# A change to a kernel

A Trainium2 kernel in Tile for eight cores. Each change is traced through the code before it is run; then its result is given, and at the end why.

## The inputs

From the reference program:

~~~python
D_MODEL = 1024
BATCH = 1
SEQ = 512
DEPTH = 2
N_MIXERS = 2
N_A_LAYERS = (DEPTH + 1) // 2
N_B_LAYERS = DEPTH // 2
RMS_EPS = 1e-6
NEG_INF = -1e30
A_GROUPS = ((128, 1), (512, 4), (2048, 16))
A_N_GROUPS = len(A_GROUPS)
A_HEADS = 16
A_HEAD_DIM = D_MODEL // A_HEADS
A_WIDTH = A_HEADS * A_HEAD_DIM
A_IN_WIDTH = A_N_GROUPS * 3 * A_WIDTH
ROPE_THETA = 10000.0
B_HEADS = 4
B_KEY_DIM = D_MODEL // 2 // B_HEADS
B_VAL_DIM = D_MODEL // B_HEADS
B_QK_WIDTH = B_HEADS * B_KEY_DIM
B_V_WIDTH = B_HEADS * B_VAL_DIM
B_GATE_RANK = 16
B_GATE_TAU = 16.0
B_CHUNK = 64
B_IN_WIDTH = 2 * B_QK_WIDTH + 2 * B_V_WIDTH + 2 * B_GATE_RANK
FFN_HIDDEN = -(-8 * D_MODEL // (3 * 256)) * 256
kernel_name = "hybrid_dilated_attn_gla_encoder"
_drawn_inputs = setup_float32
def setup_float32(seed: int = 0) -> dict:
    key = jax.random.key(0)
    ks = jax.random.split(key, 16)
    def nrm(k, shape, scale):
        return jax.random.normal(k, shape, jnp.float32) * scale
    return {
        "x": nrm(ks[0], (BATCH, SEQ, D_MODEL), 1.0),
        "attn_norm": 1.0 + nrm(ks[1], (DEPTH, D_MODEL), 0.02),
        "ffn_norm": 1.0 + nrm(ks[2], (DEPTH, D_MODEL), 0.02),
        "a_w_in": nrm(ks[3], (N_A_LAYERS, D_MODEL, A_IN_WIDTH), D_MODEL ** -0.5),
        "a_q_norm": 1.0 + nrm(ks[4], (N_A_LAYERS, A_N_GROUPS, A_HEAD_DIM), 0.02),
        "a_k_norm": 1.0 + nrm(ks[5], (N_A_LAYERS, A_N_GROUPS, A_HEAD_DIM), 0.02),
        "a_w_out": nrm(ks[6], (N_A_LAYERS, A_WIDTH, D_MODEL), A_WIDTH ** -0.5),
        "b_w_in": nrm(ks[7], (N_B_LAYERS, D_MODEL, B_IN_WIDTH), D_MODEL ** -0.5),
        "b_w_gate_f": nrm(ks[8], (N_B_LAYERS, B_GATE_RANK, B_QK_WIDTH), B_GATE_RANK ** -0.5),
        "b_gate_bias_f": nrm(ks[9], (N_B_LAYERS, B_QK_WIDTH), 0.1),
        "b_w_gate_b": nrm(ks[10], (N_B_LAYERS, B_GATE_RANK, B_QK_WIDTH), B_GATE_RANK ** -0.5),
        "b_gate_bias_b": nrm(ks[11], (N_B_LAYERS, B_QK_WIDTH), 0.1),
        "b_out_norm": 1.0 + nrm(ks[12], (N_B_LAYERS, B_HEADS, B_VAL_DIM), 0.02),
        "b_w_out": nrm(ks[13], (N_B_LAYERS, B_V_WIDTH, D_MODEL), B_V_WIDTH ** -0.5),
        "ffn_w_gate_up": nrm(ks[14], (DEPTH, D_MODEL, 2 * FFN_HIDDEN), D_MODEL ** -0.5),
        "ffn_w_down": nrm(ks[15], (DEPTH, FFN_HIDDEN, D_MODEL), FFN_HIDDEN ** -0.5),
    }
def setup_float32(seed=0):
    import zlib
    import numpy as np
    out = dict(_drawn_inputs(seed))
    spreads = {}
    factors = {'a_q_norm': 8.0,
     'a_k_norm': 8.0,
     'b_gate_bias_f': 3.728,
     'b_gate_bias_b': 3.617,
     'b_out_norm': 5.823}
    for name, (base, spread) in spreads.items():
        noise = np.random.default_rng([zlib.crc32(name.encode()), seed]).standard_normal(out[name].shape)
        drawn = base * np.exp(spread * noise) if base else spread * noise
        out[name] = __import__('jax').numpy.asarray(drawn.astype(out[name].dtype))
    for name, factor in factors.items():
        out[name] = (out[name] * factor).astype(out[name].dtype)
    return out
def setup_inputs():
    return {k: jnp.asarray(v).astype(jnp.bfloat16) for k, v in setup_float32(0).items()}
~~~

## The kernel

This version passes the check below. Parts that the changes do not touch are left out, as marked.

~~~python
import math
from contextlib import ExitStack
import ml_dtypes
import numpy as np
from concourse import bass, mybir
BF = mybir.dt.bfloat16
F16 = mybir.dt.float16
F32 = mybir.dt.float32
I32 = mybir.dt.int32
U16 = mybir.dt.uint16
AF = mybir.ActivationFunctionType
OP = mybir.AluOpType
AX = mybir.AxisListType
GROUPS = [list(range(8))]
ALL = ("core_a", "core_b", "hbm")
EPS = 1e-6
H = 352
def input_shard_spec():
    return {
        "ffn_norm": (None, ALL),
        "a_w_out": (None, None, ALL),
        "b_w_gate_f": (None, None, ("core_a", "core_b")),
        "b_gate_bias_f": (None, ("core_a", "core_b")),
        "b_w_gate_b": (None, None, ("core_a", "core_b")),
        "b_gate_bias_b": (None, ("core_a", "core_b")),
        "b_out_norm": (None, ("core_a", "core_b"), "hbm"),
        "b_w_out": (None, None, ALL),
        "ffn_w_down": (None, None, ALL),
    }
def _constants():
# ... lines 31 to 35 left out
    c["cos"] = np.tile(np.cos(ang), (4, 1))
    c["sin"] = np.tile(np.sin(ang), (4, 1))
# ... lines 38 to 50 left out
    tok = 4 * (q % 32) + q // 32
# ... lines 52 to 72 left out
    sel = np.tile((s <= t).astype(np.uint16), (1, 2))
# ... lines 74 to 79 left out
def kernel(tc, ins, outs):
    nc = tc.nc
    out = outs[0]
    V, A, PE, SP = nc.vector, nc.scalar, nc.tensor, nc.sync
    mm = PE.matmul
# ... lines 85 to 90 left out
    with tc.sbuf_pool(name="w", bufs=1) as W, tc.sbuf_pool(name="tmp", bufs=3) as T, tc.psum_pool(name="ps", bufs=8) as P:
        pool_a = ExitStack()
        WA = pool_a.enter_context(tc.sbuf_pool(name="wa", bufs=1))
        def wt(shape, dt, name, tag=None):
            return W.tile(shape, dt, name=name, **({} if tag is None else {"tag": tag}))
        def ps(name, dt=F32):
            return P.tile([128, 512 if dt == F32 else 1024], dt, name=name, tag="ps")
        def tmp(shape, dt, name, bufs=None):
            if bufs is None:
                size = shape[1] * (4 if dt == F32 else 2)
                tag, bufs = {2048: ("t2048", 5), 1024: ("t1024", 14), 512: ("t512", 6)}.get(size, (name, 3))
                return T.tile(shape, dt, name=name, tag=tag, bufs=bufs)
            return T.tile(shape, dt, name=name, bufs=bufs)
        x = ins["x"][0]
        xt = [WA.tile([128, 1024], BF, name=f"xt{a}") for a in range(4)]
# ... lines 106 to 108 left out
        k5 = WA.tile([128, 1280], F16, name="k5")
# ... lines 110 to 112 left out
        A.dma_start(out=grow[0:8, :], in_=attn_norm[0].rearrange("(k p) -> k p", p=128))
        A.dma_start(out=k5[:, 0:128], in_=d5[:, 0:128])
# ... lines 115 to 121 left out
        K = {}
# ... lines 123 to 134 left out
        for n_, i in enumerate(order):
            wA[i] = WA.tile([128, 8, 128], BF, name=f"wA{i}")
# ... lines 137 to 139 left out
        k2 = WA.tile([128, 4, 512], BF, name="k2")
        SP.dma_start(out=k2[:], in_=d2[:, :].rearrange("p (a b) -> p a b", a=4))
        xo = WA.tile([128, 4, 128], BF, name="xo")
# ... lines 143 to 150 left out
        def ffn_tiles(l, pool):
            wo[l] = pool.tile([128, 8, 128], BF, name=f"wo{l}")
            wgu[l] = pool.tile([128, 8, 2, H], BF, name=f"wgu{l}")
            wd[l] = pool.tile([128, 3, 8, 128], BF, name=f"wd{l}")
        ffn_tiles(0, W)
        def load_ffn(l):
            SP.dma_start(out=wo[l][:], in_=ins["a_w_out" if l == 0 else "b_w_out"][0].rearrange("(k p) c -> p k c", p=128))
            gu = ins["ffn_w_gate_up"][l].rearrange("(k p) c -> p k c", p=128)
            for i in range(2):
                SP.dma_start(out=wgu[l][:, :, i, :], in_=gu[:, :, bass.ds(pid * H + i * 2816, H)])
            dn = ins["ffn_w_down"][l].rearrange("(r h) c -> h r c", r=8)
            for m in range(3):
                n = 128 if m < 2 else 96
                SP.dma_start(out=wd[l][0:n, m], in_=dn[128 * m:128 * m + n])
        load_ffn(0)
        bw = ins["b_w_in"][0].rearrange("(k p) c -> p k c", p=128)
        wq = wt([128, 8, 128], BF, "wq")
        wkv = wt([128, 8, 3, 128], BF, "wkv")
        wr = wt([128, 8, 128], BF, "wr")
        wz = wt([128, 8, 32], BF, "wz")
        other = pid + 1 - 2 * (pid % 2)
        SP.dma_start(out=wz[:], in_=bw[:, :, 3072:3104])
# ... lines 173 to 176 left out
        SP.dma_start(out=wkv[:, :, 2, :], in_=bw[:, :, bass.ds(other * 128 + 1024, 128)])
        wgb = wt([33, 256], BF, "wgb")
        nc.gpsimd.memset(wgb[:], 0.0)
        SP.dma_start(out=wgb[0:16, 0:128], in_=ins["b_w_gate_f"][0])
        SP.dma_start(out=wgb[16:32, 128:256], in_=ins["b_w_gate_b"][0])
        SP.dma_start(out=wgb[32:33, 0:128], in_=ins["b_gate_bias_f"][:, :])
        SP.dma_start(out=wgb[32:33, 128:256], in_=ins["b_gate_bias_b"][:, :])
        k3 = wt([128, 256], U16, "k3")
        SP.dma_start(out=k3[:], in_=d3[:, :])
        epst = wt([128, 2], F32, "epst")
        nc.gpsimd.memset(epst[:, 0:1], EPS)
        nc.gpsimd.memset(epst[:, 1:2], -0.5 * math.log(128.0))
        v0 = WA.tile([128, 5, 128], F16, name="v0")
# ... lines 190 to 193 left out
        def evac(o_, i_):
            ev_i[0] += 1
            if ev_i[0] % 2:
                A.activation(o_, i_, AF.Copy)
            else:
                V.tensor_copy(o_, i_)
        cur = {}
        def open_collective(dsts):
            cur["stack"] = ExitStack()
            cur["cc"] = cur["stack"].enter_context(tc.collective(replica_groups=GROUPS, shared_outs=dsts, sems=len(dsts)))
            cur["n"] = 0
        def gather(dst, src, pat):
            cc = cur["cc"]
            sem = cc.sems[cur["n"]]
            cur["n"] += 1
            inc = cc.remote_dma_broadcast_einops(dst, src, remote_sem=sem, **pat)
            cc.wait_inc(sem, inc, acquire=[dst])
        AG = dict(repeat="R p f -> S p R f")
        A2A = dict(rearrange="R p S f -> S p R f")
        ORDERED = tc.manual_schedule(engines={mybir.EngineType.PE, mybir.EngineType.DVE, mybir.EngineType.Activation})
        stack = ExitStack()
        stack.enter_context(ORDERED)
        A.preload_act_table_set("natural_log_exp_and_others")
        wu = tmp([128, 512], BF, "wu")
        V.memset(wu[:], 0.0)
        wup = ps("wup")
        for i in range(13):
            mm(wup[:], wu[:, 0:128], wu[:], start=True, stop=True)
        gcol = wt([128, 14], F32, "gcol")
        gcol2 = wt([128, 4], F32, "gcol2")
        hn = WA.tile([128, 8, 512], F16, name="hn")
        st = tmp([128, 12], F32, "st")
        junk = [tmp([128, 1024], BF, "junk") for _ in range(2)]
        xn = [tmp([128, 1024], F16, "xn") for _ in range(4)]
        def rstd(a):
            A.activation(st[:, 4 + a:6 + a], st[:, a:a + 2], AF.Ln, scale=1.0 / 1024, bias=epst[:, 0:1])
            A.activation(st[:, 8 + a:10 + a], st[:, 4 + a:6 + a], AF.Exp, scale=-0.5)
        V.tensor_tensor_reduce(junk[0][:], xt[0][:], xt[0][:], 1.0, 0.0, OP.mult, OP.add, st[:, 0:1])
        A.activation(junk[1][:], xt[1][:], AF.Square, accum_out=st[:, 1:2])
        rstd(0)
        A.activation(junk[1][:], xt[3][:], AF.Square, accum_out=st[:, 3:4])
        V.tensor_tensor_reduce(junk[0][:], xt[2][:], xt[2][:], 1.0, 0.0, OP.mult, OP.add, st[:, 2:3])
        rstd(2)
        gps = ps("gps", BF)
        PE.transpose(gps[:, 0:14], grow[0:14, :], ident[0:14, 0:14])
        tps = [ps("tp", F16) for _ in range(4)]
        def x_tr(a):
            V.tensor_scalar(xn[a][:], xt[a][:], st[:, 8 + a:9 + a], None, op0=OP.mult)
        x_tr(0)
        x_tr(1)
        V.tensor_copy(gcol[:], gps[:, 0:14])
        V.tensor_scalar(gcol[:, 8:11], gcol[:, 8:11], 0.125, None, op0=OP.mult)
        x_tr(2)
        x_tr(3)
# ... lines 248 to 252 left out
        for k in range(8):
            src = tps[k // 2][:, 512 * (k % 2):512 * (k % 2) + 512]
            if k % 2 == 0:
                A.activation(hn[:, k, :], src, AF.Copy, scale=gcol[:, k:k + 1])
            else:
                V.tensor_scalar(hn[:, k, :], src, gcol[:, k:k + 1], None, op0=OP.mult)
        qk = {}
        qps, u12 = {}, {}
        kpad = WA.tile([128, 640], F16, name="kpad")
        nc.gpsimd.memset(kpad[:, 0:64], 0.0)
        nc.gpsimd.memset(kpad[:, 576:640], 0.0)
        def qk_mm(i):
            qps[i] = qp = ps("qp")
            for k in range(8):
                mm(qp[:], wA[i][:, k, :], hn[:, k, :], start=(k == 0), stop=(k == 7))
        def qk_tab(i):
            g, w = divmod(i, 3)
            gi = 8 + 3 * w + g
            cg = tmp([128, 512], F16, "cg")
            sg = tmp([128, 512], F16, "sg")
            V.tensor_scalar(cg[:], K5["cos"], gcol[:, gi:gi + 1], None, op0=OP.mult)
            V.tensor_scalar(sg[:], K5["sin"], gcol[:, gi:gi + 1], None, op0=OP.mult)
            u12[i] = (cg, sg)
        def qk_a(i):
            sq = tmp([128, 512], BF, "sq")
            A.activation(sq[:], qps[i][:], AF.Square)
            u1 = tmp([128, 512], F16, "u1")
            u2 = tmp([128, 512], F16, "u2")
            cg, sg = u12[i]
            V.tensor_tensor(u1[:], qps[i][:], cg[:], op=OP.mult)
            V.tensor_tensor(u2[:], qps[i][:], sg[:], op=OP.mult)
            u12[i] = (sq, u1, u2)
        def qk_b(i):
            sq, u1, u2 = u12[i]
            msp = ps("msp")
            mm(msp[:], K["bd"], sq[:], start=True, stop=True)
            rp = ps("rp")
            mm(rp[:], ident16, u1[:], start=True, stop=False)
            mm(rp[:], K5["rot"], u2[:], start=False, stop=True)
            u12[i] = (msp, rp)
        def qk_c(i):
# ... lines 294 to 302 left out
            qf = WA.tile([128, 512], F16, name=f"qf{i}")
# ... lines 304 to 316 left out
        v12 = WA.tile([128, 4, 256], F16, name="v12")
        hnp = hn[:].rearrange("q k (j p) -> q k p j", p=4)
        def v12_tile(p):
            vp = ps("vp")
            for i in range(2):
                for k in range(8):
                    mm(vp[:, 128 * i:128 * i + 128], hnp[:, k, p, :], wA[5 + 3 * i][:, k, :], start=(k == 0), stop=(k == 7))
            return lambda: evac(v12[:, p, :], vp[:, 0:256])
        def v0_tile(u):
            lo, hi = max(0, 128 * u - 64), min(512, 128 * u + 64)
            po = 64 if u == 0 else 0
            vp = ps("vp")
            n = hi - lo
            for k in range(8):
                mm(vp[po:po + n, 0:128], hn[:, k, lo:hi], wA[2][:, k, :], start=(k == 0), stop=(k == 7))
            return lambda: evac(v0[po:po + n, u, :], vp[po:po + n, 0:128])
        ev = v12_tile(0)
# ... lines 334 to 340 left out
        U = [dict(c=u // 4, pp=u // 2 % 2, h=u % 2) for u in range(8)]
        def at_score(u):
            c, pp, h = u["c"], u["pp"], u["h"]
            hs = slice(64 * h, 64 * h + 64)
            u["sc"] = sc = ps("sc")
            for i in range(4):
                p, b = 2 * pp + i // 2, 2 * c + i % 2
                mm(sc[32 * i:32 * i + 32, 0:256], qs[0, 0][hs, p, 32 * b:32 * b + 32], kpad[hs, 128 * b:128 * b + 256],
                   start=True, stop=True, skip_group_check=True)
            for g in (1, 2):
                for i in range(2):
                    mm(sc[64 * i:64 * i + 64, 128 + 128 * g:256 + 128 * g], qs[g, 0][hs, 2 * pp + i, 64 * c:64 * c + 64],
                       qs[g, 1][hs, 2 * pp + i, :], start=True, stop=True, skip_group_check=True)
        def at_max(u):
            u["nm"] = nm = tmp([128, 4], F32, "nm")
            u["ng"] = ng = tmp([128, 512], F32, "ng")
            V.tensor_tensor_reduce(ng[:], u["sc"][:], k2[:, 2 * u["c"] + u["pp"], :], -1.0, 3e38, OP.add, OP.min, nm[:, 0:1])
        def at_exp(u):
            nm = u["nm"]
            u["pe"] = pe = tmp([128, 512], F16, "pe")
            A.activation(pe[:], u["ng"][:], AF.Exp, scale=-1.0, bias=nm[:, 0:1], accum_out=nm[:, 1:2])
        def at_diag(u):
            nm = u["nm"]
            V.reciprocal(nm[:, 2:3], nm[:, 1:2])
            u["dg"] = dg = tmp([128, 128], F16, "dg")
            V.tensor_scalar(dg[:], ident16, nm[:, 2:3], None, op0=OP.mult)
        def at_pt(u):
            u["pt"] = pt = ps("pt")
            for i in range(4):
                mm(pt[:, 128 * i:128 * i + 128], u["pe"][:, 128 * i:128 * i + 128], u["dg"][:], start=True, stop=True)
            u["pts"] = pts = tmp([128, 512], F16, "pts")
            A.activation(pts[:], pt[:], AF.Copy)
        pos = {}
        def at_pv(u):
# ... lines 375 to 379 left out
            for i in range(2):
# ... lines 381 to 383 left out
                for b in range(2):
                    o = 64 * i + 32 * b
                    for w in range(2):
                        mm(po[hs, o:o + 32], v0[:, 2 * c + b + w, 64 * h:64 * h + 64], pts[:, 128 * w + o:128 * w + o + 32],
                           start=False, stop=(b == 1 and w == 1), skip_group_check=True)
            if h == 1:
                o = oca[2 * c + pp]
                V.tensor_copy(o[:], po[:, 0:128])
                gather(CA[c].eo[pp], o[:], AG)
        class Block:
            def __init__(self, dst, hf, gain, name):
                self.dst, self.hf, self.gain, self.name = dst, hf, gain, name
            def a(self):
                self.pay = wt([128, 130], BF, f"pay_{self.name}", f"pay_{self.name[1:]}")
                self.sq = tmp([128, 128], BF, "hsq")
                V.tensor_tensor(self.sq[:], self.hf, self.hf, op=OP.mult)
                A.activation(self.pay[:, 0:128], self.hf, AF.Copy, scale=self.gain)
            def b(self):
                sp = ps("sp")
                mm(sp[:, 0:1], self.sq[:], K["ones"][:, 0:1], start=True, stop=True)
                V.tensor_scalar(self.pay[:, 128:129], sp[:, 0:1], EPS / 8, None, op0=OP.add)
                V.scalar_tensor_tensor(self.pay[:, 129:130], sp[:, 0:1], EPS / 8, self.pay[:, 128:129], op0=OP.add, op1=OP.subtract)
                gather(self.dst, self.pay[:], AG)
        def scale_a(ev):
            b = ev.shape[1]
            ms = tmp([128, b], F32, "ms")
            V.tensor_reduce(ms[:], ev[:, :, :, 128:130], axis=AX.XY, op=OP.add)
            y = tmp([128, b], F32, "ny0")
            V.tensor_scalar(y[:].bitcast(I32), ms[:].bitcast(I32), -0.5, 1597463007.0, op0=OP.mult, op1=OP.add)
            for c_ in (-3.0, -12.0):
                t, z = tmp([128, b], F32, "nt"), tmp([128, b], F32, "ny")
                for s_ in range(b):
                    V.scalar_tensor_tensor(t[:, s_:s_ + 1], y[:, s_:s_ + 1], ms[:, s_:s_ + 1], y[:, s_:s_ + 1], op0=OP.mult, op1=OP.mult)
                for s_ in range(b):
                    V.scalar_tensor_tensor(z[:, s_:s_ + 1], t[:, s_:s_ + 1], c_, y[:, s_:s_ + 1], op0=OP.add, op1=OP.mult)
                y = z
            dgs = []
            for s_ in range(b):
                dg = tmp([128, 128], F32, "dgf")
                V.tensor_scalar(dg[:], identf, y[:, s_:s_ + 1], 1.0 / 16, op0=OP.mult, op1=OP.mult)
                dgs.append(dg)
            return dgs, y
        def scale_b(dgs):
            rp = ps("rbp")
            for s_, dg in enumerate(dgs):
                mm(rp[:, 128 * s_:128 * s_ + 128], onesf, dg[:], start=True, stop=True)
            return rp
        def hidden(m):
            return 128 if m < 2 else 96
        class Chunk:
            def __init__(self, l, n, slot, res, tiles):
                self.l, self.n, self.slot, self.res = l, n, slot, res
                self.eo, self.ev, self.ha = tiles
                self.hf = self.tile([128, n], F32, "hf")
                self.blocks = [Block(self.ev[:, i], self.hf[:, 128 * i:128 * i + 128], gcol2[:, 1 + l:2 + l], f"{l}{slot}{i}") for i in range(n // 128)]
            def tile(self, shape, dt, name):
                return wt(shape, dt, f"{name}_{self.l}{self.slot}", f"{name}_{self.slot}")
            def out_proj_a(self, i):
                op = ps("op")
                for r in range(8):
                    mm(op[:, 0:128], wo[self.l][:, r, :], self.eo[i][:, r, :], start=(r == 0), stop=(r == 7))
                hs = slice(128 * i, 128 * i + 128)
                V.tensor_tensor(self.hf[:, hs], op[:, 0:128], self.res[:, hs], op=OP.add)
                self.blocks[i].a()
            def out_proj_b(self, i):
                self.blocks[i].b()
            def gate_up(self, m):
                l, n, h = self.l, self.n, hidden(m)
                if m == 0:
                    self.hid = self.tile([128, 3, n], BF, "hid")
                    self.rb = self.tile([128, n], F32, "rb")
                    dgs, self.y = scale_a(self.ev)
                gp = ps("gp")
                up = gp if n == 128 else ps("up")
                o = 128 if n == 128 else 0
                for i, t in enumerate((gp[0:h, 0:n], up[0:h, o:o + n])):
                    for r in range(8):
                        mm(t.rearrange("q (a b) -> q a b", b=128), wgu[l][:, r, i, 128 * m:128 * m + h], self.ev[:, :, r, 0:128],
                           start=(r == 0), stop=(r == 7))
                if m == 0:
                    rp = scale_b(dgs)
                    A.activation(self.rb[:], rp[:, 0:n], AF.Copy)
                gs = tmp([128, n], BF, "gs")
                V.tensor_tensor(gs[0:h, :], gp[0:h, 0:n], self.rb[0:h, :], op=OP.mult)
                sl = tmp([128, n], BF, "sl")
                A.activation(sl[0:h, :], gs[0:h, :], AF.Silu)
                V.tensor_tensor(self.hid[0:h, m, :], up[0:h, o:o + n], sl[0:h, :], op=OP.mult)
                gather(self.ha[0:h, m], self.hid[0:h, m, :], AG)
            def down(self, ms=(0, 1, 2)):
                if ms[0] == 0:
                    self.dp = ps("dp")
                for m in ms:
                    h = hidden(m)
                    for r in range(8):
                        mm(self.dp[:, 0:self.n], wd[self.l][0:h, m, r, :], self.ha[0:h, m, r, :], start=(m == 0 and r == 0),
                           stop=(m == 2 and r == 7), skip_group_check=True)
            def add(self, out_):
                yt = tmp([128, self.n], F32, "yt")
                V.tensor_tensor(yt[:], self.dp[:, 0:self.n], self.rb[:], op=OP.mult)
                for i in range(self.n // 128):
                    hs = slice(128 * i, 128 * i + 128)
                    V.tensor_tensor(out_[:, hs], yt[:, hs], self.hf[:, hs], op=OP.add)
            def down_t(self, ms=(0, 1, 2)):
                b = self.n // 128
                if ms[0] == 0:
                    self.dt = [ps("dt") for _ in range(b)]
                for m in ms:
                    h = hidden(m)
                    for s_ in range(b):
                        for r in range(8):
                            mm(self.dt[s_][:, 0:128], self.ha[0:h, m, r, 128 * s_:128 * s_ + 128], wd[self.l][0:h, m, r, :],
                               start=(m == 0 and r == 0), stop=(m == 2 and r == 7), skip_group_check=True)
            def residual_t(self):
                b = self.n // 128
                t = ps("hft")
                for s_ in range(b):
                    PE.transpose(t[:, 128 * s_:128 * s_ + 128], self.hf[:, 128 * s_:128 * s_ + 128], identf)
                self.hft = self.tile([128, self.n], F32, "hft")
                A.activation(self.hft[:], t[:, 0:self.n], AF.Copy)
                self.yr = self.tile([128, b], F32, "yr")
                V.tensor_scalar(self.yr[:], self.y[:], 1.0 / 16, None, op0=OP.mult)
            def finish(self, ef, tok):
                b = self.n // 128
                pf = self.tile([128, b, 128], BF, "pf")
                for s_ in range(b):
                    V.scalar_tensor_tensor(pf[:, s_, :], self.dt[s_][:, 0:128], self.yr[:, s_:s_ + 1], self.hft[:, 128 * s_:128 * s_ + 128],
                                           op0=OP.mult, op1=OP.add)
                gather(ef, pf[:], dict(repeat="R p t f -> S p t R f"))
                SP.dma_start(out=out[0, tok:tok + self.n, :].rearrange("(t p) (r f) -> p t r f", p=128, r=8), in_=ef)
        h2 = wt([128, 512], F32, "h2")
        evb = wt([128, 2, 2, 8, 130], BF, "evb")
        oca = [wt([128, 128], BF, f"oca{i}") for i in range(4)]
        dsts, CA = [], []
        for c in range(2):
            eo = wt([128, 2, 8, 128], BF, f"eo0{c}", f"eo{c}")
            ev = wt([128, 2, 8, 130], BF, f"ev0{c}", f"ev{c}")
            ha = wt([128, 3, 8, 256], BF, f"ha0{c}", f"ha{c}")
            C = Chunk(0, 256, c, xres[:, 256 * c:256 * c + 256], ([eo[:, 0], eo[:, 1]], ev, ha))
            C.next = [Block(evb[:, c, i], h2[:, 256 * c + 128 * i:256 * c + 128 * i + 128], gcol2[:, 0:1], f"b{c}{i}") for i in range(2)]
            CA.append(C)
            dsts += [eo[:, 0], eo[:, 1], ev[:, 0], ev[:, 1], ha[:, 0], ha[:, 1], ha[0:96, 2], evb[:, c, 0], evb[:, c, 1]]
        open_collective(dsts)
        out_steps = {7: lambda: CA[0].out_proj_a(0), 8: lambda: CA[0].out_proj_b(0),
                     9: lambda: CA[0].out_proj_a(1), 10: lambda: CA[0].out_proj_b(1)}
        extra = {0: 1, 1: 2, 2: 3}
        for s_ in range(11):
            if s_ < 8:
                at_score(U[s_])
                at_max(U[s_])
            if s_ in extra:
                vev = v12_tile(extra[s_])
            if 1 <= s_ < 9:
                at_diag(U[s_ - 1])
            if 2 <= s_ < 10:
                at_pt(U[s_ - 2])
            if s_ < 8:
# ... lines 540 to 544 left out
            if s_ == 5:
                xps = ps("xps", BF)
                for p in range(4):
                    PE.transpose(xps[:, 128 * p:128 * p + 128], xo[:, p, :], ident)
                A.activation(xres[:].rearrange("q (c p j) -> q p c j", c=2, p=4), xps[:, 0:512].rearrange("q (p c j) -> q p c j", p=4, c=2), AF.Copy)
                gps2 = ps("gps2", BF)
                PE.transpose(gps2[:, 0:4], grow2[0:4, :], ident[0:4, 0:4])
                V.tensor_copy(gcol2[:], gps2[:, 0:4])
            if s_ in out_steps:
                out_steps[s_]()
        A.preload_act_table(AF.Silu)
        def next_a(C):
            c = C.slot
            C.add(h2[:, 256 * c:256 * c + 256])
            for b in C.next:
                b.a()
        def next_b(C):
            for b in C.next:
                b.b()
        pools = ExitStack()
        BW = dict(z=(lambda r: wz[:, r, :], 32), r=(lambda r: wr[:, r, :], 128), q=(lambda r: wq[:, r, :], 128),
                  k=(lambda r: wkv[:, r, 0, :], 128), v=(lambda r: wkv[:, r, 1, :], 128), x=(lambda r: wkv[:, r, 2, :], 128))
        pool_a.close()
        WB = pools.enter_context(tc.sbuf_pool(name="wb", bufs=1, reuse_waits="tile"))
        class Half:
            def __init__(self, c):
                self.c = c
                self.t = {n_: WB.tile([128, 256], BF, name=f"{n_}T{c}") for n_ in "qkvx"}
                self.t["z"] = WB.tile([33, 256], BF, name=f"zT{c}")
                self.t["r"] = WB.tile([128, 256], F32, name=f"rT{c}")
                nc.gpsimd.memset(self.t["z"][32:33, :], 1.0)
                self.la = WB.tile([128, 2, 256], BF, name=f"la{c}")
                self.qt = WB.tile([128, 2, 256], BF, name=f"qt{c}")
                self.kt = WB.tile([128, 2, 256], BF, name=f"kt{c}")
                self.kv = WB.tile([128, 2, 3, 128], BF, name=f"kv{c}")
                self.ke = WB.tile([128, 2, 2, 128], BF, name=f"ke{c}")
                self.dec = WB.tile([128, 2, 2, 2], F32, name=f"dec{c}")
                self.am = WB.tile([128, 256], BF, name=f"am{c}")
                self.sr = WB.tile([128, 256], BF, name=f"sr{c}")
                self.ps = {}
            def start(self):
                self.dgs, _ = scale_a(evb[:, self.c])
            def mm(self, names):
                t = ps("bp")
                for i, n_ in enumerate(names):
                    lhs, n = BW[n_]
                    for r in range(8):
                        mm(t[0:n, 256 * i:256 * i + 256].rearrange("q (a b) -> q a b", b=128), lhs(r), evb[:, self.c, :, r, 0:128],
                           start=(r == 0), stop=(r == 7))
                    self.ps[n_] = t[0:n, 256 * i:256 * i + 256]
            def scale(self):
                rp = scale_b(self.dgs)
                self.rb = tmp([128, 256], F32, "rbB")
                A.activation(self.rb[:], rp[:, 0:256], AF.Copy)
            def ev(self, names):
                for n_ in names:
                    n = 32 if n_ == "z" else 128
                    V.tensor_tensor(self.t[n_][0:n, :].rearrange("q (w p j) -> q p w j", w=2, p=4),
                                    self.ps[n_].rearrange("q (p w j) -> q p w j", p=4, w=2),
                                    self.rb[0:n, :].rearrange("q (p w j) -> q p w j", p=4, w=2), op=OP.mult)
            def gates(self):
                gp = ps("gatep")
                for w in range(2):
                    mm(gp[:, 256 * w:256 * w + 256], self.t["z"][0:33, 128 * w:128 * w + 128], wgb[:], start=True, stop=True)
                ab = tmp([128, 512], F32, "ab")
                A.activation(ab[:], gp[:], AF.Abs)
                mn = tmp([128, 512], F32, "mn")
                V.tensor_scalar(mn[:], gp[:], 0.0, None, op0=OP.min)
                ex = tmp([128, 512], F32, "ex")
                A.activation(ex[:], ab[:], AF.Exp, scale=-1.0)
                l1 = tmp([128, 512], F32, "l1")
                A.activation(l1[:], ex[:], AF.Ln, bias=1.0)
                self.mn, self.l1 = mn, l1
            def gates2(self):
                V.tensor_tensor(self.la[:], self.mn[:].rearrange("q (a b) -> q a b", a=2),
                                self.l1[:].rearrange("q (a b) -> q a b", a=2), op=OP.subtract)
            def tokens(self):
                for w in range(2):
                    t = ps("kvp", BF)
                    for i, n_ in enumerate("kvx"):
                        PE.transpose(t[:, 128 * i:128 * i + 128], self.t[n_][:, 128 * w:128 * w + 128], ident)
                    V.tensor_copy(self.kv[:, w], t[:, 0:384].rearrange("q (a b) -> q a b", a=3))
            def decay(self):
                la = self.la
                bp = ps("bcum")
                for d in range(2):
                    for w in range(2):
                        o = 256 * d + 128 * w
                        mm(bp[:, o:o + 128], la[:, w, 128 * d:128 * d + 128], K["m1" if d == 0 else "m2"], start=True, stop=True)
                sp = ps("suf")
                for d in range(2):
                    for w in range(2):
                        o = 256 * d + 128 * w
                        mm(sp[:, o:o + 128], K["m3" if d == 0 else "m4"], la[:, w, 128 * d:128 * d + 128], start=True, stop=True)
                tot = ps("tot")
                for w in range(2):
                    for d in range(2):
                        o = 4 * w + 2 * d
                        mm(tot[:, o:o + 2], la[:, w, 128 * d:128 * d + 128], K["mt"][:, 2 * d:2 * d + 2], start=True, stop=True)
                self.en = en = tmp([128, 512], BF, "en")
                self.ep = ep = tmp([128, 512], BF, "ep")
                self.es = es = tmp([128, 512], BF, "es")
                A.activation(en[:], bp[:], AF.Exp, scale=-1.0)
                A.activation(ep[:], bp[:], AF.Exp, bias=epst[:, 1:2])
                A.activation(es[:], sp[:], AF.Exp)
                A.activation(self.dec[:], tot[:, 0:8].rearrange("q (a b c) -> q a b c", a=2, b=2), AF.Exp)
            def mults(self):
                for o_, i_, e_ in ((self.kt, self.t["k"], self.en), (self.qt, self.t["q"], self.ep)):
                    V.tensor_tensor(o_[:], i_[:].unsqueeze(1).to_broadcast([128, 2, 256]),
                                    e_[:].rearrange("q (a b) -> q a b", a=2), op=OP.mult)
            def ends(self):
                V.tensor_tensor(self.ke[:], self.kv[:, :, 0, :].unsqueeze(1).to_broadcast([128, 2, 2, 128]),
                                self.es[:].rearrange("q (a b c) -> q a b c", a=2, b=2), op=OP.mult)
            def intra(self):
                ap = ps("ap")
                for d in (1, 0):
                    for w in range(2):
                        ws = slice(128 * w, 128 * w + 128)
                        mm(ap[:, 256 * d + 128 * w:256 * d + 128 * w + 128], self.kt[:, d, ws], self.qt[:, d, ws], start=True, stop=True)
                A.activation(self.am[:], ap[:, 256:512], AF.Copy)
                V.copy_predicated(self.am[:], k3[:], ap[:, 0:256])
            def silu_r(self):
                rT = self.t["r"]
                rc = tmp([128, 256], F32, "rc")
                V.tensor_scalar(rc[:], rT[:], -80.0, None, op0=OP.max)
                A.activation(rc[:], rc[:], AF.Exp, scale=-1.0)
                A.activation(rc[:], rc[:], AF.Ln, bias=1.0)
                A.activation(rc[:], rc[:], AF.Exp, scale=-1.0)
                V.scalar_tensor_tensor(self.sr[:], rT[:], gcol2[:, 3:4], rc[:], op0=OP.mult, op1=OP.mult)
            def kvs(self, d, w):
                kp = ps("kvs")
                mm(kp[:, 0:256], self.ke[:, d, w, :], self.kv[:, w, 1:3, :], start=True, stop=True)
                return kp[:, 0:256]
            def out_mm(self):
                self.op = op = ps("opp")
                for e in range(2):
                    for w in range(2):
                        ws = slice(128 * w, 128 * w + 128)
                        jobs = [(self.kv[:, w, 1 + e, :], self.am[:, ws])]
                        for d in range(2):
                            if (d, 2 * self.c + w) in sx:
                                jobs.append((sx[d, 2 * self.c + w][:, 128 * e:128 * e + 128], self.qt[:, d, ws]))
                        o = 256 * e + 128 * w
                        for i, (l_, r_) in enumerate(jobs):
                            mm(op[:, o:o + 128], l_, r_, start=(i == 0), stop=(i == len(jobs) - 1))
                sq = tmp([128, 512], BF, "sq")
                A.activation(sq[:], op[:], AF.Square)
                msp = ps("omsp")
                for e in range(2):
                    mm(msp[:, 0:256], K["o256"], sq[:, 256 * e:256 * e + 256], start=(e == 0), stop=(e == 1))
                ln = tmp([128, 256], F32, "lnB")
                A.activation(ln[:], msp[:, 0:256], AF.Ln, bias=epst[:, 0:1])
                self.rq = tmp([128, 256], BF, "rqB")
                A.activation(self.rq[:], ln[:], AF.Exp, scale=-0.5)
            def out_ev(self, dst):
                V.tensor_tensor(self.sr[:], self.sr[:], self.rq[:], op=OP.mult)
                V.tensor_tensor(dst.rearrange("q (w j p) -> q w p j", w=2, p=4),
                                self.op[:, 0:256].rearrange("q (w p j) -> q w p j", w=2, p=4),
                                self.sr[:].rearrange("q (w p j) -> q w p j", w=2, p=4), op=OP.mult)
        sx = {}
        def state(name, prev, dec, kp):
            t = WB.tile([128, 256], F32, name=name)
            if prev is None:
                V.tensor_copy(t[:], kp)
            else:
                V.scalar_tensor_tensor(t[:], prev[:], dec, kp, op0=OP.mult, op1=OP.add)
            return t
        def enter(d, w, st):
            sx[d, w] = WB.tile([128, 256], BF, name=f"sx{d}{w}")
            A.activation(sx[d, w][:], st[:], AF.Copy, scale=G[w // 2].dec[:, w % 2, d, 1:2])
        G = [Half(c) for c in range(2)]
        def f1():
            A.preload_act_table_set("natural_log_exp_and_others")
            g = G[0]
            g.start()
            g.mm("zr")
            g.scale()
            g.mm("q")
            g.ev("zr")
        def f2():
            g = G[0]
            g.gates()
            g.mm("k")
        def f3():
            g, n = G
            g.ev("qk")
            g.silu_r()
            g.gates2()
            g.mm("vx")
            g.decay()
            g.ev("vx")
            g.tokens()
            g.mults()
            n.start()
            n.mm("zr")
            g.intra()
            n.scale()
        C0, C1 = CA
        C1.out_proj_a(0)
        C0.gate_up(0)
        C1.out_proj_b(0)
        C1.out_proj_a(1)
        C0.gate_up(1)
        C1.out_proj_b(1)
        C0.gate_up(2)
        C1.gate_up(0)
        C0.down()
        next_a(C0)
        C1.gate_up(1)
        next_b(C0)
        C1.gate_up(2)
        C1.down((0, 1))
        f1()
        C1.down((2,))
        next_a(C1)
        f2()
        next_b(C1)
        f3()
        cur["stack"].close()
        ffn_tiles(1, WB)
        V.memset(wo[1][0:1, 0, 0:1], 0.0)
        V.memset(wgu[1][0:1, 0, 0:2, 0:1], 0.0)
        V.memset(wd[1][0:1, :, 0, 0:1], 0.0)
        load_ffn(1)
        g, n = G
        n.ev("z")
        n.mm("q")
        n.gates()
        n.ev("r")
        g.ends()
        n.mm("k")
        n.ev("qk")
        s1 = state("sf1", None, None, g.kvs(0, 0))
        n.silu_r()
        n.gates2()
        n.mm("vx")
        s2 = state("sf2", s1, g.dec[:, 1, 0, 0:1], g.kvs(0, 1))
        kb1 = state("kb1", None, None, g.kvs(1, 1))
        enter(0, 1, s1)
        n.decay()
        n.ev("vx")
        n.tokens()
        n.mults()
        n.ends()
        enter(0, 2, s2)
        n.intra()
        t2 = state("sb2", None, None, n.kvs(1, 1))
        enter(1, 2, t2)
        s3 = state("sf3", s2, n.dec[:, 0, 0, 0:1], n.kvs(0, 0))
        enter(0, 3, s3)
        t1 = state("sb1", t2, n.dec[:, 0, 1, 0:1], n.kvs(1, 0))
        t0 = state("sb0", t1, g.dec[:, 1, 1, 0:1], kb1[:])
        ob = [wt([128, 256], BF, f"ob{c}") for c in range(2)]
        dsts, CB = [], []
        eo0, eo1 = [wt([128, 2, 8, 128], BF, f"eo1{c}", f"eo{c}") for c in range(2)]
        ev0, ev1 = [wt([128, 2, 8, 130], BF, f"ev1{c}", f"ev{c}") for c in range(2)]
        ha0, ha1 = wt([128, 2, 3, 8, 128], BF, "ha10", "ha0"), wt([128, 3, 8, 256], BF, "ha11", "ha1")
        ef0, ef1 = [wt([128, 2, 8, 128], BF, f"ef{c}") for c in range(2)]
        resn = []
        for c in range(2):
            r_ = wt([128, 256], F32, f"resn{c}")
            nc.gpsimd.tensor_copy(r_[:].rearrange("q (j p) -> q j p", p=4), h2[:, 256 * c:256 * c + 256].rearrange("q (p j) -> q j p", p=4))
            resn.append(r_)
        CX = Chunk(1, 256, 1, resn[1][:], ([eo1[:, 0], eo1[:, 1]], ev1, ha1))
        CY = [Chunk(1, 128, f"y{i}", resn[0][:, 128 * i:128 * i + 128], ([eo0[:, i]], ev0[:, i:i + 1], ha0[:, i])) for i in range(2)]
        for C in (CX, *CY):
            dsts += C.eo + [b.dst for b in C.blocks] + [C.ha[0:hidden(m), m] for m in range(3)]
        open_collective(dsts + [ef1[:], ef0[:, 0:1], ef0[:, 1:2]])
        n.out_mm()
        enter(1, 1, t1)
        enter(1, 0, t0)
        g.out_mm()
        n.out_ev(ob[1][:])
        for i in range(2):
            gather(CX.eo[i], ob[1][:, 128 * i:128 * i + 128], AG)
        g.out_ev(ob[0][:])
        for i in range(2):
            gather(CY[i].eo[0], ob[0][:, 128 * i:128 * i + 128], AG)
        A.preload_act_table(AF.Silu)
        Y0, Y1 = CY
        CX.out_proj_a(0)
        CX.out_proj_a(1)
        CX.out_proj_b(0)
        CX.out_proj_b(1)
        Y0.out_proj_a(0)
        Y1.out_proj_a(0)
        Y0.out_proj_b(0)
        Y1.out_proj_b(0)
        CX.gate_up(0)
        CX.gate_up(1)
        CX.gate_up(2)
        CX.residual_t()
        Y0.gate_up(0)
        Y0.gate_up(1)
        Y0.gate_up(2)
        CX.down_t()
        CX.finish(ef1[:], 256)
        Y0.residual_t()
        Y1.gate_up(0)
        Y1.gate_up(1)
        Y1.gate_up(2)
        Y1.residual_t()
        Y0.down_t()
        Y0.finish(ef0[:, 0:1], 0)
        Y1.down_t((0, 1))
        Y1.down_t((2,))
        Y1.finish(ef0[:, 1:2], 128)
        cur["stack"].close()
        stack.close()
        pools.close()
~~~

## The check

Each version is built for the chip and then run in the instruction-level simulator with its race detector on. The run must end, and the outputs must be finite and agree with the reference within bounds. A version can fail by a data race, a semaphore race, a deadlock, NaN or inf, wrong values, a read of memory that it has not written, or a refusal by the build. The simulator fills memory that was never written with NaN and refuses most reads of bytes that still belong to an earlier tile. Tile gives a tile its slot at its first write; tiles of one tag take their slots in the order in which the code first writes them, while other ready work may be reordered; a deadlock over slots is found when the kernel is built. The race detector takes semaphore waits and drains, with what follows from them, as order. Queue order serves between TensorE's matmuls and transposes, except in the row-tile case below; on another engine it does not order a compute instruction's write after an earlier compute instruction's read, whatever the distance. It also counts as data races, when nothing orders them, two engines on one PSUM bank and 32-partition quadrant, reads included; two matmuls from different row tiles of one tiling mode into one bank and quadrant; and two Pool instructions in which different Q7 cores both read or both write the same 16 partitions, the cores being counted from each operand's start partition. A wait on an engine's compute instruction covers its earlier compute instructions. Most reads of SBUF or PSUM bytes last written under another tensor's name are refused, padding included.

## Change 1, to the kernel above

~~~diff
--- before.py
+++ after.py
@@ -214,8 +214,12 @@
         stack = ExitStack()
         stack.enter_context(ORDERED)
         A.preload_act_table_set("natural_log_exp_and_others")
-        wu = tmp([128, 512], BF, "wu")
+        wu = wt([128, 512], BF, "wu")
         V.memset(wu[:], 0.0)
+        def warm(n):
+            t = ps("warm")
+            for _ in range(n):
+                mm(t[:, 0:128], wu[:, 0:128], wu[:, 0:128], start=True, stop=True)
         wup = ps("wup")
         for i in range(13):
             mm(wup[:], wu[:, 0:128], wu[:], start=True, stop=True)
@@ -447,12 +451,15 @@
                 self.blocks[i].a()
             def out_proj_b(self, i):
                 self.blocks[i].b()
-            def gate_up(self, m):
+            def gate_up(self, m, mid=None):
                 l, n, h = self.l, self.n, hidden(m)
                 if m == 0:
                     self.hid = self.tile([128, 3, n], BF, "hid")
                     self.rb = self.tile([128, n], F32, "rb")
-                    dgs, self.y = scale_a(self.ev)
+                    dgs, y = scale_a(self.ev)
+                    if l == 1:
+                        self.yr = self.tile([128, n // 128], F32, "yr")
+                        V.tensor_scalar(self.yr[:], y[:], 1.0 / 16, None, op0=OP.mult)
                 gp = ps("gp")
                 up = gp if n == 128 else ps("up")
                 o = 128 if n == 128 else 0
@@ -460,6 +467,8 @@
                     for r in range(8):
                         mm(t.rearrange("q (a b) -> q a b", b=128), wgu[l][:, r, i, 128 * m:128 * m + h], self.ev[:, :, r, 0:128],
                            start=(r == 0), stop=(r == 7))
+                    if i == 0 and mid is not None:
+                        mid()
                 if m == 0:
                     rp = scale_b(dgs)
                     A.activation(self.rb[:], rp[:, 0:n], AF.Copy)
@@ -500,8 +509,6 @@
                     PE.transpose(t[:, 128 * s_:128 * s_ + 128], self.hf[:, 128 * s_:128 * s_ + 128], identf)
                 self.hft = self.tile([128, self.n], F32, "hft")
                 A.activation(self.hft[:], t[:, 0:self.n], AF.Copy)
-                self.yr = self.tile([128, b], F32, "yr")
-                V.tensor_scalar(self.yr[:], self.y[:], 1.0 / 16, None, op0=OP.mult)
             def finish(self, ef, tok):
                 b = self.n // 128
                 pf = self.tile([128, b, 128], BF, "pf")
@@ -523,8 +530,8 @@
             CA.append(C)
             dsts += [eo[:, 0], eo[:, 1], ev[:, 0], ev[:, 1], ha[:, 0], ha[:, 1], ha[0:96, 2], evb[:, c, 0], evb[:, c, 1]]
         open_collective(dsts)
-        out_steps = {7: lambda: CA[0].out_proj_a(0), 8: lambda: CA[0].out_proj_b(0),
-                     9: lambda: CA[0].out_proj_a(1), 10: lambda: CA[0].out_proj_b(1)}
+        out_steps = {6: lambda: CA[0].out_proj_a(0), 7: lambda: CA[0].out_proj_b(0),
+                     8: lambda: CA[0].out_proj_a(1), 9: lambda: CA[0].out_proj_b(1)}
         extra = {0: 1, 1: 2, 2: 3}
         for s_ in range(11):
             if s_ < 8:
@@ -687,8 +694,12 @@
                         o = 256 * e + 128 * w
                         for i, (l_, r_) in enumerate(jobs):
                             mm(op[:, o:o + 128], l_, r_, start=(i == 0), stop=(i == len(jobs) - 1))
-                sq = tmp([128, 512], BF, "sq")
-                A.activation(sq[:], op[:], AF.Square)
+                self.sq = tmp([128, 512], BF, "sq")
+                A.activation(self.sq[:], op[:], AF.Square)
+                self.os = tmp([128, 256], F32, "os")
+                V.tensor_tensor(self.os[:], op[:, 0:256], self.sr[:], op=OP.mult)
+            def out_rms(self):
+                sq = self.sq
                 msp = ps("omsp")
                 for e in range(2):
                     mm(msp[:, 0:256], K["o256"], sq[:, 256 * e:256 * e + 256], start=(e == 0), stop=(e == 1))
@@ -697,10 +708,9 @@
                 self.rq = tmp([128, 256], BF, "rqB")
                 A.activation(self.rq[:], ln[:], AF.Exp, scale=-0.5)
             def out_ev(self, dst):
-                V.tensor_tensor(self.sr[:], self.sr[:], self.rq[:], op=OP.mult)
                 V.tensor_tensor(dst.rearrange("q (w j p) -> q w p j", w=2, p=4),
-                                self.op[:, 0:256].rearrange("q (w p j) -> q w p j", w=2, p=4),
-                                self.sr[:].rearrange("q (w p j) -> q w p j", w=2, p=4), op=OP.mult)
+                                self.os[:].rearrange("q (w p j) -> q w p j", w=2, p=4),
+                                self.rq[:].rearrange("q (w p j) -> q w p j", w=2, p=4), op=OP.mult)
         sx = {}
         def state(name, prev, dec, kp):
             t = WB.tile([128, 256], F32, name=name)
@@ -709,91 +719,91 @@
             else:
                 V.scalar_tensor_tensor(t[:], prev[:], dec, kp, op0=OP.mult, op1=OP.add)
             return t
-        def enter(d, w, st):
-            sx[d, w] = WB.tile([128, 256], BF, name=f"sx{d}{w}")
-            A.activation(sx[d, w][:], st[:], AF.Copy, scale=G[w // 2].dec[:, w % 2, d, 1:2])
+        def enter(d, w, st, eng=None):
+            sx[d, w] = t = WB.tile([128, 256], BF, name=f"sx{d}{w}")
+            sc = G[w // 2].dec[:, w % 2, d, 1:2]
+            if eng is None:
+                A.activation(t[:], st, AF.Copy, scale=sc)
+            else:
+                V.tensor_scalar(t[:], st, sc, None, op0=OP.mult)
         G = [Half(c) for c in range(2)]
-        def f1():
-            A.preload_act_table_set("natural_log_exp_and_others")
-            g = G[0]
-            g.start()
-            g.mm("zr")
-            g.scale()
-            g.mm("q")
-            g.ev("zr")
-        def f2():
-            g = G[0]
-            g.gates()
-            g.mm("k")
-        def f3():
-            g, n = G
-            g.ev("qk")
-            g.silu_r()
-            g.gates2()
-            g.mm("vx")
-            g.decay()
-            g.ev("vx")
-            g.tokens()
-            g.mults()
-            n.start()
-            n.mm("zr")
-            g.intra()
-            n.scale()
         C0, C1 = CA
         C1.out_proj_a(0)
+        C1.out_proj_b(0)
         C0.gate_up(0)
-        C1.out_proj_b(0)
         C1.out_proj_a(1)
-        C0.gate_up(1)
-        C1.out_proj_b(1)
+        C0.gate_up(1, lambda: C1.out_proj_b(1))
         C0.gate_up(2)
-        C1.gate_up(0)
+        for m in range(3):
+            C1.gate_up(m)
         C0.down()
         next_a(C0)
-        C1.gate_up(1)
+        C1.down((0,))
         next_b(C0)
-        C1.gate_up(2)
-        C1.down((0, 1))
-        f1()
-        C1.down((2,))
+        C1.down((1, 2))
+        A.preload_act_table_set("natural_log_exp_and_others")
         next_a(C1)
-        f2()
+        warm(12)
         next_b(C1)
-        f3()
         cur["stack"].close()
+        g, n = G
         ffn_tiles(1, WB)
+        g.start()
+        g.mm("zr")
+        g.scale()
+        g.ev("z")
+        n.mm("zr")
+        g.gates()
+        g.ev("r")
+        n.start()
+        n.scale()
+        g.mm("q")
+        n.ev("z")
+        n.gates()
+        n.ev("r")
+        g.gates2()
+        g.ev("q")
+        n.mm("q")
+        g.mm("k")
         V.memset(wo[1][0:1, 0, 0:1], 0.0)
         V.memset(wgu[1][0:1, 0, 0:2, 0:1], 0.0)
         V.memset(wd[1][0:1, :, 0, 0:1], 0.0)
         load_ffn(1)
-        g, n = G
-        n.ev("z")
-        n.mm("q")
-        n.gates()
-        n.ev("r")
+        g.decay()
+        g.ev("k")
+        n.gates2()
+        n.ev("q")
+        n.mm("k")
+        g.mults()
+        g.mm("vx")
+        n.decay()
+        n.ev("k")
+        g.intra()
+        n.mults()
+        g.ev("vx")
+        n.mm("vx")
+        g.silu_r()
+        g.tokens()
+        n.intra()
         g.ends()
-        n.mm("k")
-        n.ev("qk")
+        n.ev("vx")
+        n.silu_r()
         s1 = state("sf1", None, None, g.kvs(0, 0))
-        n.silu_r()
-        n.gates2()
-        n.mm("vx")
+        enter(0, 1, s1[:])
+        n.tokens()
+        n.ends()
         s2 = state("sf2", s1, g.dec[:, 1, 0, 0:1], g.kvs(0, 1))
-        kb1 = state("kb1", None, None, g.kvs(1, 1))
-        enter(0, 1, s1)
-        n.decay()
-        n.ev("vx")
-        n.tokens()
-        n.mults()
-        n.ends()
-        enter(0, 2, s2)
-        n.intra()
-        t2 = state("sb2", None, None, n.kvs(1, 1))
-        enter(1, 2, t2)
+        enter(0, 2, s2[:])
+        t2p = n.kvs(1, 1)
+        enter(1, 2, t2p)
+        t2 = state("sb2", None, None, t2p)
         s3 = state("sf3", s2, n.dec[:, 0, 0, 0:1], n.kvs(0, 0))
-        enter(0, 3, s3)
+        enter(0, 3, s3[:], V)
         t1 = state("sb1", t2, n.dec[:, 0, 1, 0:1], n.kvs(1, 0))
-        t0 = state("sb0", t1, g.dec[:, 1, 1, 0:1], kb1[:])
+        enter(1, 1, t1[:], V)
+        kb1 = g.kvs(1, 1)
+        t0 = state("sb0", t1, g.dec[:, 1, 1, 0:1], kb1)
+        enter(1, 0, t0[:], V)
         ob = [wt([128, 256], BF, f"ob{c}") for c in range(2)]
         dsts, CB = [], []
         eo0, eo1 = [wt([128, 2, 8, 128], BF, f"eo1{c}", f"eo{c}") for c in range(2)]
@@ -811,9 +821,9 @@
             dsts += C.eo + [b.dst for b in C.blocks] + [C.ha[0:hidden(m), m] for m in range(3)]
         open_collective(dsts + [ef1[:], ef0[:, 0:1], ef0[:, 1:2]])
         n.out_mm()
-        enter(1, 1, t1)
-        enter(1, 0, t0)
         g.out_mm()
+        n.out_rms()
+        g.out_rms()
         n.out_ev(ob[1][:])
         for i in range(2):
             gather(CX.eo[i], ob[1][:, 128 * i:128 * i + 128], AG)
@@ -830,25 +840,13 @@
         Y1.out_proj_a(0)
         Y0.out_proj_b(0)
         Y1.out_proj_b(0)
-        CX.gate_up(0)
-        CX.gate_up(1)
-        CX.gate_up(2)
-        CX.residual_t()
-        Y0.gate_up(0)
-        Y0.gate_up(1)
-        Y0.gate_up(2)
-        CX.down_t()
-        CX.finish(ef1[:], 256)
-        Y0.residual_t()
-        Y1.gate_up(0)
-        Y1.gate_up(1)
-        Y1.gate_up(2)
-        Y1.residual_t()
-        Y0.down_t()
-        Y0.finish(ef0[:, 0:1], 0)
-        Y1.down_t((0, 1))
-        Y1.down_t((2,))
-        Y1.finish(ef0[:, 1:2], 128)
+        for C in (CX, Y0, Y1):
+            for m in range(3):
+                C.gate_up(m)
+        for C, ef, tok in ((CX, ef1[:], 256), (Y0, ef0[:, 0:1], 0), (Y1, ef0[:, 1:2], 128)):
+            C.residual_t()
+            C.down_t()
+            C.finish(ef, tok)
         cur["stack"].close()
         stack.close()
         pools.close()
~~~

### Trace

1. The diff, hunk by hunk.
- `wu` moves from tag `t1024` to pool `W` (1,024 B); `warm(n)` opens one `ps` bank.
- `gate_up` gains `mid`; `yr` is computed there for `l == 1` and `self.y` goes.
- `residual_t` loses its `yr` lines.
- `out_steps` moves from 7..10 to 6..9.
- `out_mm` splits: `self.sq`, new `self.os` (tag `t1024`); `out_rms` holds the rest; `out_ev` multiplies `os` by `rq`.
- `enter` takes an AP and an optional engine.
- `f1`, `f2`, `f3` go; the two halves are interleaved after the first collective closes; `kb1` and `t2p` stay in PSUM.
- The layer-1 tail becomes two loops.

2. `wu` and `warm`. `V.memset(wu[:], 0.0)` writes all 512 columns, and `warm` reads columns 0:128, so every byte read is written under that name. The 12 matmuls write one bank that nobody reads, all with the same full row tile, and the tile is free after the last. W grows by 1,024 B, while WB loses `kb1` (256 fp32 = 1,024 B). The WA phase alone grows; its total includes unseen lines and cannot be formed.

3. `out_steps`. Does `out_proj_a(0)` at step 6 come before its data? It reads `eo[0]`, gathered when U[1] (c=0, pp=0, h=1) ends `at_pv`; the call sits in lines left out. U[7] must be finished by step 10, which with a constant lag bounds the lag at 3: U[1] by step 4, U[3] by step 6. Residual `xres` and `gcol2` are written at `s_ == 5`, in code before step 6. `out_proj_a(1)` at step 8 follows U[3]. The data therefore has a writer earlier in code, whatever the transfer time; `cc.wait_inc(sem, inc, acquire=[dst])` supplies the wait.

4. Semaphore counts. Layer 0 has 9 destinations per chunk, 18 in all; gathers are eo 4, ev 4, ha 6, evb 4 = 18. Layer 1 has 7 + 5 + 5 + 3 = 20; gathers are eo 4, ev 4, ha 9, ef 3 = 20. `cur["n"]` gives each call its own semaphore, in an order that is the same on every core, so reordering calls shares none.

5. `gate_up(1, lambda: C1.out_proj_b(1))`. After the `gp` group closes at r=7, `b()` opens `sp` and one matmul needs `self.sq`, written by `C1.out_proj_a(1)` earlier. `n` is 256, so `up` is another bank, first written after `mid`. Vector order is the two `pay` writes, then `gs`. Tag `hsq` has 3 buffers and at most two are live. Nothing waits forward.

6. `yr`. `scale_a` returns the last `ny` tile, and `V.tensor_scalar(self.yr[:], y[:], 1.0 / 16, ...)` reads it at once; shapes are [128,2] for CX and [128,1] for Y0, Y1. `finish` reads `self.yr` only in layer 1, where the branch ran at m=0. The old long life of `ny` (3 slots, two per call) is shortened.

7. Layer-0 tail. C0.down opens `dp`, `next_a(C0)` reads it. `C1.down((0,))` opens its own `dp`, which `C1.down((1, 2))` completes with start only at m=0, r=0. All Silu calls come before `A.preload_act_table_set`; after it come Copy, Abs, Exp, Ln, Square, a set change in program order on ScalarE.

8. PSUM slots in the interleave, eight banks, numbering first writes: 1 g.zr, 2 g.rbp, 3 n.zr, 4 g.gatep, 5 n.rbp, 6 g.q, 7 n.gatep, 8 n.q, 9 g.k, 10–12 g.decay, 13 n.k, 14 g.vx, 15–17 n.decay, 18 g.intra, 19 n.vx, 20–21 g.tokens, 22 n.intra. Does a bank need a reader that comes later in its engine's order? In strict rotation #9 would take #1, last read by `g.ev("r")`, earlier. #16 would take #8, read by `n.ev("q")`, placed before `n.decay()`. #17 would take #9, read by `g.ev("k")`, earlier. #22 would take #14, read by `g.ev("vx")`, earlier. #19 is read by `n.ev("vx")` before the first `kvs`. Each release precedes its reuse in code, and the engines follow code order, so no cycle forms.

9. Tag `t2048`, 5 slots: g.ab, g.mn, g.ex, g.l1, n.ab, then n.mn takes g.ab (read by g.ex's producer). In strict rotation n.ex would take g.mn, freed by `g.gates2()`, which stands later in code than `n.gates()`. Is that a cycle? ScalarE would wait at n.ex; VectorE has only n.mn and `n.ev("r")` before `g.gates2`, and these need `gatep`, n.zr and n.rb, all produced ahead of n.ex. VectorE reaches `g.gates2` and frees it. With a free-list, g.ex's slot serves sooner. Tag `t1024` counts two rb, six en/ep/es, two rc, two sq, two os = 14; in strict rotation #15, n's `lnB`, would reuse g.rb, long dead.

10. Producers before readers. `mults` for g follows `g.decay`, `ev("q")`, `ev("k")`; `tokens` follows `ev("vx")`; `ends` follows `tokens`; `kvs` follows `ends`. For n the same holds. `n.start` reads `evb[:, 1]`, acquired at `next_b(C1)`. The three memsets still precede `load_ffn(1)` on the same tiles.

11. States. `enter(1, 2, t2p)` is ScalarE reading a bank that `V.tensor_copy` in `state` also reads; `out_mm` likewise has Square and `os` reading `op`. The Trainium skill's PSUM page says two engines reading one bank and quadrant collide. Does something order them? Both reads are of one PSUM tile, and Tile's bank-overlap tracking serializes two engines' accesses to one bank of a tensor. That closes both. `kb1` is the sole PSUM tensor input of its `scalar_tensor_tensor` (`t1` is SBUF, `dec` a pointer scalar), so the one-PSUM-input limit on that same page holds. `enter(..., V)` takes fp32 SBUF and an fp32 [128,1] scalar. All six `sx` entries now precede `n.out_mm`, including (1,1) and (1,0), needed by g.

12. Values. Formerly `op * (sr * rq)`, now `(op * sr) * rq` with `os` in fp32: same column order, since `op` and `sr` used one rearrangement, and one bf16 rounding fewer. `sr` is ready from `silu_r`.

13. Layer-1 loops. `residual_t`, `down_t`, `finish` read `hf`, `ha`, `yr`, `hft` after all gate-ups; at most two `dt` banks and one `hft` per chunk. Each `ha` is a separate tile or slice, so holding it longer overwrites nothing.

14. Weighing: no printed line gives a fault. The riskiest new access is the double read of `t2p` by ScalarE and VectorE, closed by Tile's same-bank serialization. Residual doubt lies in unseen lines and in the WA-phase space. The forecast is that it passes.

Verdict before the run: it passes the check (chance of passing: 83 in 100).

### Result

The version passed the check.

## Why change 1 passed

A near version deadlocked:

~~~text
concourse.bass_interp.DeadlockException: Deadlock detected!
Tile ny_2033 (needed by I-2035, InstTensorScalarPtr from kernel.py::422) is waiting for a slot of tag 'ny' (without tag= or offset=, a tile's tag is its name) of pool 'tmp' (bufs=3); all of that tag's slots are held by ny_1843, ny_1942, ny_2029.
If the tiles on a line above must be live at the same time, raise bufs= for their tag or give some of them another tag.
Core 0, ins I-2037, InstTensorScalarPtr from kernel.py::427 deadlocked waiting for instruction I-2035, InstTensorScalarPtr from kernel.py::422 to complete in instruction I-2037
[cut]
~~~

From that version to this one:

~~~diff
--- before.py
+++ after.py
@@ -457,5 +457,8 @@
                     self.hid = self.tile([128, 3, n], BF, "hid")
                     self.rb = self.tile([128, n], F32, "rb")
-                    dgs, self.y = scale_a(self.ev)
+                    dgs, y = scale_a(self.ev)
+                    if l == 1:
+                        self.yr = self.tile([128, n // 128], F32, "yr")
+                        V.tensor_scalar(self.yr[:], y[:], 1.0 / 16, None, op0=OP.mult)
                 gp = ps("gp")
                 up = gp if n == 128 else ps("up")
@@ -507,6 +510,4 @@
                 self.hft = self.tile([128, self.n], F32, "hft")
                 A.activation(self.hft[:], t[:, 0:self.n], AF.Copy)
-                self.yr = self.tile([128, b], F32, "yr")
-                V.tensor_scalar(self.yr[:], self.y[:], 1.0 / 16, None, op0=OP.mult)
             def finish(self, ef, tok):
                 b = self.n // 128
~~~

The place that decides is tag `ny`. `tmp([128, b], F32, "ny")` matches no listed size, so it gets 3 slots under its own name, and each `scale_a` call takes two: a first iterate and the returned `y`.

The change runs `gate_up` for CX, Y0 and Y1 before any `residual_t`. In the near version `self.y` was read in `residual_t`, so the returned tiles of CX and Y0 stay held. Y1's first iterate then fills the third slot and its second has none. The message shows this: `ny_2033` waits while `ny_1843`, `ny_1942` and `ny_2029` hold all three; by the code's order these are the returned tiles of CX and Y0 and Y1's first iterate, which I-2035 itself still reads. The reads that would free the first two are VectorE multiplies standing later in VectorE's code order, which `ORDERED` keeps, so I-2035 can never start and I-2037 waits on it.

`V.tensor_scalar(self.yr[:], y[:], 1.0 / 16, None, op0=OP.mult)` now follows `scale_a` at once and copies the result into a `W` tile. No `ny` tile outlives its own `gate_up(0)` (or, in `Half`, its own `start`), so two slots are live at most. The slot count comes from the code, and the message states the slot rule. The passing kernel kept the late read, but `CX.residual_t()` stood before `Y0.gate_up(0)` and `Y0.residual_t()` before `Y1.gate_up(0)`.

The trace in hindsight. The forecast was right. Step 6 decided it: it saw that the `yr` write reads `y` at once, counted "3 slots, two per call", and called the long life shortened. It did not combine this with the loops of step 13, where a held `y` per chunk would need a fourth slot, and step 14 named `t2p` as the riskiest access instead. Recounted: 18 and 20 semaphores against as many gathers, 22 PSUM tiles up to `n.intra`, 14 `t1024` tiles before `lnB`. Step 3 rested on left-out lines and a constant lag. The pass settles, for the simulator, the doubts over WA space, the two readers of `t2p` and of `op`, and the `at_pv` timing; it says nothing about the chip.

To carry over. When several calls are moved ahead of the code that reads their returned pool tiles, count per tag the results held plus the temporaries of the last call against its slots, and check whether the freeing read stands later on the engine that is waiting.
